# A change to a kernel

A Trainium2 kernel in raw Bass. Each change is traced through the code before it is run; then its result is given, and at the end why.

## The inputs

From the reference program:

~~~python
D_MODEL = 1024
BATCH = 1
SEQ = 512
DEPTH = 2
N_MIXERS = 2
N_CONV_LAYERS = (DEPTH + 1) // 2
N_ATTN_LAYERS = DEPTH // 2
CONV_WIDTH = 3
N_HEADS = 16
HEAD_DIM = D_MODEL // N_HEADS
GRID_W = 64
WIN_H_MAX = 8
WIN_W = 16
D_FF = 4 * D_MODEL
NORM_EPS = 1e-6
kernel_name = "hybrid_shortconv_natten2d_encoder"
_drawn_inputs = setup_inputs
def setup_inputs(seed: int = 0) -> dict:
    key = jax.random.key(seed)
    ks = jax.random.split(key, 16)
    d = D_MODEL
    f32 = jnp.float32
    nrm = lambda k, shp, s: jax.random.normal(k, shp, f32) * s
    return {
        "x": nrm(ks[0], (BATCH, SEQ, d), 1.0),
        "norm_mix": 1.0 + nrm(ks[1], (DEPTH, d), 0.05),
        "conv_w_in": nrm(ks[2], (N_CONV_LAYERS, d, 3 * d), d ** -0.5),
        "conv_w": nrm(ks[3], (N_CONV_LAYERS, CONV_WIDTH, d), CONV_WIDTH ** -0.5),
        "conv_w_out": nrm(ks[4], (N_CONV_LAYERS, d, d), d ** -0.5),
        "attn_w_qkv": nrm(ks[5], (N_ATTN_LAYERS, d, 3 * d), d ** -0.5),
        "attn_rpb": nrm(ks[6], (N_ATTN_LAYERS, N_HEADS, 2 * WIN_H_MAX - 1, 2 * WIN_W - 1), 0.5),
        "attn_w_o": nrm(ks[7], (N_ATTN_LAYERS, d, d), d ** -0.5),
        "norm_mlp": 1.0 + nrm(ks[8], (DEPTH, d), 0.05),
        "mlp_w_up": nrm(ks[9], (DEPTH, d, D_FF), d ** -0.5),
        "mlp_w_down": nrm(ks[10], (DEPTH, D_FF, d), D_FF ** -0.5),
        "norm_final": 1.0 + nrm(ks[11], (d,), 0.05),
    }
def setup_inputs(seed=0):
    import zlib
    import numpy as np
    out = dict(_drawn_inputs(seed))
    spreads = {}
    factors = {}
    for name, (base, spread) in spreads.items():
        noise = np.random.default_rng([zlib.crc32(name.encode()), seed]).standard_normal(out[name].shape)
        drawn = base * np.exp(spread * noise) if base else spread * noise
        out[name] = __import__('jax').numpy.asarray(drawn.astype(out[name].dtype))
    for name, factor in factors.items():
        out[name] = (out[name] * factor).astype(out[name].dtype)
    return out
~~~

## The kernel

This version passes the check below. Parts that the changes do not touch are left out, as marked.

~~~python
import concourse.bass as bass
from concourse import mybir
from contextlib import ExitStack
P = 128
D = 1024
SEQ = 512
KT = D // P
HEADS = 16
HD = D // HEADS
ROWS, GW, WIN = 8, 64, 16
CHUNKS = 4
EPS = 1e-6
# ... lines 13 to 19 left out
W_WO = W_QK + 16
W_MLP1 = W_WO + 14
W_END = W_MLP1 + MLP_UNITS
# ... lines 23 to 45 left out
def mlp_first(n, c):
    return (W_MLP1 if n else W_MLP0) + (22 + 28 * (c - 1) if c else 0)
# ... lines 48 to 93 left out
def ring_of(w):
    if w < W_OUT:
        return w
    for first, at in ((W_MLP0, W_OUT), (W_MLP1, W_OUT + 52)):
        if first <= w < first + 8:
            return at + w - first
    if W_V <= w < W_MLP1:
        return W_OUT + 8 + w - W_V
    return None
# ... lines 103 to 106 left out
def part_of(w):
    if W_V <= w < W_V + 16 and w - W_V not in (4, 5):
        at = w - W_V
        name = [p for p, first in V_UNIT.items() if first == at - at % 2][0]
        return 0, PART[name], at % 2
    if W_WO <= w < W_MLP1:
        return 1, PART[WO_ORDER[(w - W_WO) // 2]], (w - W_WO) % 2
    return None
UNIT_OF_RING = [w for w in range(W_END) if ring_of(w) is not None]
# ... lines 116 to 136 left out
def encoder(nc, x, x_tok, wave, weights, blocks, sevens, small, gains, rpb, out):
# ... lines 138 to 140 left out
    with ctx:
# ... lines 142 to 157 left out
        ones = sb("ones", [P, P])
        ident = sb("ident", [P, P])
        tok = sb("tok", [P, 5, 4])
        sqa = sb("sqa", [P, 4, 2, 4])
        nrm = sb("nrm", [P, 6, 4])
# ... lines 163 to 305 left out
        chain = sem("chain")
# ... lines 307 to 310 left out
        std_ready = sem("std_ready")
# ... lines 312 to 333 left out
        sq_acc = sem("sq_acc")
        rms_ready = sem("rms_ready")
# ... lines 336 to 380 left out
            return (y_in[role], 16 * q) if q else (y_first[role], 16)
        def source(w):
            r = ring_of(w)
            if r is not None:
                return raw_all[:, D * (r % 4):D * (r % 4 + 1)], raw_in[r % 4], 16 * (r // 4)
            q = [t for t in range(N_MATRIX) if MATRIX[t][0] <= w < MATRIX[t][0] + 14][0]
            pos, u = divmod(w - MATRIX[q][0], 2)
            name = MATRIX[q][1][pos]
            role, there, count = {"P1": ("Y11", *loaded(q, "Y11")), "P2": ("Y21", *loaded(q, "Y21")),
                                  "P3": ("Y22", *loaded(q, "Y22")), "P5": ("Y12", t_sum, 2 * q + 1),
                                  "P6": ("T2", t_sum, 2 * q + 2), "P7": ("Y11", t3_in, 16 * (q + 1)),
                                  "P4": ("Y21", t4_in, 16 * (q + 1))}[name]
            return room[ROOMS[q][role]][:, D * u:D * (u + 1)], there, count
        def a_place(n, half):
            return KT + 2 * KT * (n - 1) + KT * half
        def x_count(tc, pos):
            return {"P1": 4, "P2": 12, "P6": 15, "P5": 16}.get(order_of(tc)[pos], 13 + pos)
        def pos_of(tc, name):
            return order_of(tc).index(name)
        def block_count(tc, name):
            order = order_of(tc)
            return {"P4": 1, "P1": 2, "P5": 3, "P6": 4, "P2": 5, order[4]: 6}.get(name, 7)
        def block_source(tc, pos):
            return X_BLOCK[{"P1": "X11", "P2": "X12", "P4": "X22", "P5": "X22", "P7": "X21", "P6": "X11",
                            "P3": "X12"}[order_of(tc)[pos]]]
        block = ctx.enter_context(nc.Block())
        @block.sync
        def _(sp):
            sp.dma_start(par[:], small).then_inc(par_in, 16)
            for k in range(KT):
                sp.dma_start(xT[:, k, :], x[k]).then_inc(x_in[k], 16)
                if k:
                    sp.dma_start(raw_all[:, 4 * P * k:4 * P * (k + 1)], wave[k]).then_inc(first_in[k], 16)
            plain = [w for w in UNIT_OF_RING if part_of(w) is None]
            def ring_source(r):
                w = UNIT_OF_RING[r]
                if part_of(w) is None:
                    return weights[plain.index(w)]
                i, part, u = part_of(w)
                at = slice(D * u, D * u + D)
                return sevens[i, Y_ROLES.index(part)][:, at] if part in Y_ROLES else t_dram[i][int(part[1]) - 1][:, at]
            def load_ring(first, last):
                for r in range(first, last):
                    sp.wait_ge(w_split, UNIT_OF_RING[r - 4] + 1)
                    if UNIT_OF_RING[r] in (W_V, W_WO):
                        sp.wait_ge(t_made[0 if UNIT_OF_RING[r] == W_V else 1], 16 * 4)
                    sp.dma_start(raw_all[:, D * (r % 4):D * (r % 4 + 1)], ring_source(r)).then_inc(raw_in[r % 4], 16)
                    if r == 16:
                        sp.wait_ge(ssq_added, KT - 1)
                        for t in range(4):
                            sp.dma_start(xs[:, t, :], x_tok[t]).then_inc(xs_in, 16)
            def load_matrix(q, roles=LOAD_ORDER):
                before = {at: role for role, at in ROOMS[q - 1].items()}
                for role in roles:
                    was = before[ROOMS[q][role]]
                    if q == SEQ_ATTN:
                        sp.wait_ge(pv_done, 2 * KT)
                        sp.wait_ge(s_lo["S4"], 2)
                    elif was != "free":
                        sp.wait_ge(w_split, part_end(q - 1, LAST_USE[was]))
                    elif q in (2, SEQ_ATTN + 1):
                        sp.wait_ge(x_lo, 19 * by_unit(1 if q == 2 else CHUNKS + 1) + 16)
                    else:
                        sp.wait_ge(w_split, part_end(q - 2, "P4"))
                    if was == "T2" and q != SEQ_ATTN:
                        sp.wait_ge(t3_in, 16 * q)
                        sp.wait_ge(t4_in, 16 * q)
                    sp.dma_start(room[ROOMS[q][role]], blocks[q, Y_ROLES.index(role)]).then_inc(y_in[role], 16)
            load_ring(4, W_OUT + 4)
            load_matrix(1)
            load_ring(W_OUT + 4, W_OUT + 8)
# ... lines 452 to 458 stand in the diff
                load_ring(ends[i], ends[i + 1])
            for q in range(SEQ_ATTN + 1, N_MATRIX):
                load_matrix(q)
            sp.wait_ge(out_act, 1)
            sp.dma_start(out[1], xn[1]).then_inc(stored, 16)
            sp.wait_ge(out_act, 2)
            sp.dma_start(out[0], xn[0]).then_inc(stored, 16)
            sp.wait_ge(out_act, 3)
            sp.dma_start(out[2][:, 512:D], xn[2][:, 512:D]).then_inc(stored, 16)
            for t in (2, 3):
                sp.wait_ge(out_ready, t - 1)
                sp.dma_start(out[t][:, 0:512], xn[t][:, 0:512]).then_inc(stored, 16)
            sp.wait_ge(stored, 16 * 5)
        @block.gpsimd
        def _(pool):
            def add_sums(q):
                at = ROOMS[q]
                pool.wait_ge(t_sum, 2 * q + 2)
                pool.wait_ge(w_split, part_end(q, "P1"))
                pool.dma_start(room[at["Y11"]], room[at["T2"]], accum_op=ALU.add).then_inc(t3_in, 16)
                pool.wait_ge(w_split, part_end(q, "P2"))
                pool.dma_start(room[at["Y21"]], room[at["T2"]], accum_op=ALU.add).then_inc(t4_in, 16)
            def load_bias(j):
                if j > 1:
                    pool.wait_ge(s_free, 2 * (j - 1))
                pool.dma_start(head_bias[j % 2], bias_dram[:, 2 * j:2 * j + 2, :]).then_inc(bias_in[j % 2], 16)
            pool.memset(ones[:], 1.0).then_inc(const_ready, 1)
            pool.memset(ident[:], 0.0).then_inc(const_ready, 1)
            pool.wait_ge(const_ready, 2)
            pool.affine_select(out=ident[:], in_=ident[:], compare_op=ALU.not_equal, fill=1.0, base=0,
                               pattern=[[-1, P]], channel_multiplier=1).then_inc(const_ready, 1)
            pool.memset(zp, 0.0).then_inc(pad_zero, 1)
            pool.memset(sqa[:], 0.0).then_inc(sqa_zero, 1)
            pool.memset(masked, MASKED).then_inc(masks, 1)
            pool.wait_ge(ssq_added, KT - 1)
            for r in range(ROWS):
                pool.dma_start(rows_dram[:, r, :, :], rpb[:, :, 7 - r:15 - r]).then_inc(rows_in, 16)
            pool.wait_ge(masks, 1)
            for j in range(KT):
                pool.dma_start(bias_dram[:, 2 * j:2 * j + 2, :], masked.rearrange("p (h k) -> p h k", h=2)
                               ).then_inc(masked_out, 16)
            for role in LOAD_ORDER:
                pool.dma_start(room[ROOMS[0][role]], blocks[0, Y_ROLES.index(role)]).then_inc(y_first[role], 16)
            pool.dma_start(gb[:], gains).then_inc(gb_in, 16)
            pool.wait_ge(rows_in, 16 * ROWS)
            pool.wait_ge(masked_out, 16 * KT)
            for c in range(WIN):
                for blk in (0, 1, 3):
                    col = WIN * blk + c
                    start = min(max(col - WIN // 2, 0), GW - WIN)
                    at, first = start - KEYS[blk][0], start - col + WIN - 1
                    dst = bias_dram[8 * c:8 * c + 8, :, BIAS_AT[blk] + 8 * at:BIAS_AT[blk] + 8 * at + 128]
                    src = rows_dram[:, :, first:first + WIN, :].rearrange("h r c k -> r h (c k)")
                    pool.dma_start(dst, src).then_inc(tiles_in, 16)
            def negative_in(i, u):
                pool.dma_start(negated[2 * i + u], sevens[i, 3 * u]).then_inc(seven_in[2 * i + u], 16)
            def t_copies(i):
                for t, role in ((0, "Y12"), (2, "Y11"), (3, "Y21")):
                    pool.dma_start(t_dram[i][t], sevens[i, Y_ROLES.index(role)]).then_inc(t_copied, 16)
            def t1_made(i):
                pool.wait_ge(t_copied, 16 * 3 * (i + 1))
                pool.wait_ge(negatives, 2 * i + 1)
                pool.dma_start(t_dram[i][0], negated[2 * i], accum_op=ALU.add).then_inc(t_made[i], 16)
            def t2_stored(i):
                pool.wait_ge(negatives, 2 * i + 2)
                pool.dma_start(t_dram[i][1], negated[2 * i + 1]).then_inc(t_stored, 16)
            def t2_made(i):
                pool.wait_ge(t_stored, 16 * (i + 1))
                pool.wait_ge(t_made[i], 16)
                pool.dma_start(t_dram[i][1], t_dram[i][0], accum_op=ALU.add).then_inc(t_made[i], 16)
            def t34_made(i):
                pool.wait_ge(t_made[i], 16 * 2)
                for t in (2, 3):
                    pool.dma_start(t_dram[i][t], t_dram[i][1], accum_op=ALU.add).then_inc(t_made[i], 16)
            negative_in(0, 0)
            t_copies(0)
            t1_made(0)
            pool.wait_ge(t_made[0], 16)
            negative_in(0, 1)
            add_sums(0)
            t2_stored(0)
            t2_made(0)
# ... lines 541 to 550 stand in the diff
            load_bias(1)
            t1_made(1)
            t2_stored(1)
            t2_made(1)
            pool.memset(v_shift[3][HD:P, :], 0.0).then_inc(shift_zero, 1)
            pool.wait_ge(v_add, 4)
            for half in range(2):
                f = slice(512 * half, 512 * half + 512)
                for s in range(4):
                    if s:
                        pool.dma_start(v_shift[s - 1][HD:P, f], v_tile[s][0:HD, f]).then_inc(v_in[half], 16)
                    pool.dma_start(v_shift[s][0:HD, f], v_tile[s][HD:P, f]).then_inc(v_in[half], 16)
            t34_made(1)
            for j in range(2, KT):
                load_bias(j)
            for q in range(SEQ_ATTN, N_MATRIX):
                add_sums(q)
            last = N_SECOND - 1
            pool.wait_ge(gb_in, 16)
            pool.wait_ge(xb_lo, 7 * by_block(last) + 7)
            for t in range(2):
                pool.wait_ge(adds, adds_after(last, "P2") - 1 + t)
                pool.tensor_tensor(xg[t][:, 0:512], xs[:, t, 0:512], gb[:, 0:512], ALU.mult).then_inc(xg_ready, 1)
            pool.wait_ge(adds, adds_after(last, "P3"))
            pool.wait_ge(rms_ready, 7)
            for t in (1, 0):
                pool.tensor_tensor(xg[t][:, 512:D], xs[:, t, 512:D], gb[:, 512:D], ALU.mult).then_inc(xg_ready, 1)
            for t in range(2):
                pool.wait_ge(adds, adds_after(last, "P7") - 3 + t)
                pool.tensor_tensor(xw[t], xs[:, 2 + t, 512:D], gb[:, 512:D], ALU.mult).then_inc(xw_ready, 1)
        @block.tensor
        def _(pe):
            def three(dst, sh, sl, mh, ml, start, stop, again=False):
                nc.tensor.matmul(dst, sh, mh, start=start, stop=False, skip_group_check=again)
                nc.tensor.matmul(dst, sh, ml, start=False, stop=False, skip_group_check=again)
                return nc.tensor.matmul(dst, sl, mh, start=False, stop=stop, skip_group_check=again)
            def unit(w, b, half=None, ready=None, ks=range(KT)):
                wh, wl = first_form(wh_all, w), first_form(wl_all, w)
                cols = slice(0, SEQ) if half is None else slice(256 * half, 256 * half + 256)
                pe.wait_ge(w_split, w + 1)
                for k in ks:
                    if ready is not None:
                        pe.wait_ge(a_ready, ready + max(k + 1, 2))
                    last = three(bank[b][:, cols], wh[:, k, :], wl[:, k, :], a_h[:, k, cols], a_l[:, k, cols],
                                 k == 0, k == KT - 1, half is not None)
                if half != 0 and KT - 1 in ks:
                    last.then_inc(unit_done, 1)
            def transposes(n, half):
                for t in range(2):
                    pe.wait_ge(xn_odd if t else xn_even, 2 * (n - 1) + half + 1)
                    for k in range(KT):
                        b = norm_banks(n, half)[k // 2]
                        at = 256 * (k % 2) + P * t
                        last = nc.tensor.transpose(bank[b][:, at:at + P], xn[2 * half + t][:, P * k:P * k + P], ident[:])
                        if t and k % 2:
                            last.then_inc(tr_done, 1)
            def second(tc):
                order = order_of(tc)
                for pos, name in enumerate(order):
                    w = second_first(tc) + 2 * pos
                    b = first_bank(tc, name)
                    if name == "P1":
                        pe.wait_ge(adds, adds_before(tc))
                        if tc == 0:
                            pe.wait_ge(h_ready, 6)
                        elif tc in BY_UNIT:
                            pe.wait_ge(relu_done, 8 * (by_unit(tc) - 1) + 6)
                        else:
                            pe.wait_ge(c_sum, 3 * by_block(tc) + 1)
                    if name == "P5" and tc == 0:
                        pe.wait_ge(h_ready, 8)
                    if name == "P5" and tc not in BY_UNIT:
# ... lines 623 to 789 left out
            for _ in range(11):
                nc.tensor.matmul(bank[5][:, 0:P], ones[:], ident[:], start=True, stop=True)
# ... lines 792 to 801 left out
            for k in range(1, KT):
# ... lines 803 to 814 left out
                if k == KT - 2:
                    pe.wait_ge(ssq_added, KT - 1)
                    for t in range(4):
                        last = nc.tensor.matmul(sums[:, t:t + 1], ssq[:, P * t:P * t + P], ones[:, 0:1],
# ... lines 819 to 821 left out
            nc.tensor.matmul(spread[:], ones[:], diag, start=True, stop=True).then_inc(spread_done, 1)
# ... lines 823 to 899 left out
            pe.wait_ge(w_split, W_MLP1)
# ... lines 901 to 909 left out
        def _(act):
# ... lines 911 to 938 left out
            def root(n, half):
                act.wait_ge(var_ready, 1 + 2 * (n - 1) + half + 1)
                at = slice(2 * half, 2 * half + 2)
                nc.scalar.activation(nrm[:, 2, at], nrm[:, 1, at], ACT.Sqrt).then_inc(std_ready, 1)
            def normalised(n, t):
                act.wait_ge(rms_ready, 2 * (n - 1) + t // 2 + 1)
                nc.scalar.activation(xn[t], xs[:, t, :], ACT.Copy, scale=nrm[:, 5, t:t + 1]).then_inc(xn_even, 1)
            def last_root(t):
                act.wait_ge(var_ready, 9)
                act.wait_ge(sq_acc, sum(SQ_PER) - 1 + t)
                nc.scalar.activation(nrm[:, 2, 2 + t:3 + t], sqa[:, 3, 0, 2 + t:3 + t], ACT.Sqrt, scale=1.0 / D,
                                     bias=nrm[:, 0, 2 + t:3 + t]).then_inc(std_ready, 1)
            def last_result(t):
                act.wait_ge(xw_ready, t + 1)
                act.wait_ge(rms_ready, 8 + t)
                nc.scalar.activation(xn[2 + t][:, 512:D], xw[t], ACT.Copy, scale=nrm[:, 5, 2 + t:3 + t]).then_inc(out_act, 1)
# ... lines 955 to 1013 left out
            def second(tc):
# ... lines 1015 to 1042 left out
                else:
                    act.wait_ge(xg_ready, 3)
                    act.wait_ge(rms_ready, 7)
                    nc.scalar.activation(xn[1], xg[1], ACT.Copy, scale=nrm[:, 5, 1:2]).then_inc(out_act, 1)
# ... lines 1047 to 1053 left out
                for t in range(2):
                    act.wait_ge(adds, adds_after(tc, "P7") + t + 1)
                    squares(n, 2 + t, 0)
                    if n == 4:
                        last_root(t)
                        if t == 0:
                            act.wait_ge(xg_ready, 4)
                            nc.scalar.activation(xn[0], xg[0], ACT.Copy, scale=nrm[:, 5, 0:1]).then_inc(out_act, 1)
# ... lines 1062 to 1093 left out
            nc.scalar.activation(tok[:, 4, :], ones[:, 0:4], ACT.Copy)
# ... lines 1095 to 1106 left out
            nc.scalar.activation(wh_all[:, 0, 0:512], raw_all[:, 0:512], ACT.Copy).then_inc(half_hi, 1)
            act.wait_ge(var_ready, 1)
            nc.scalar.activation(tok[:, 1, :], tok[:, 0, :], ACT.Sqrt).then_inc(std_ready, 1)
            act.wait_ge(unit_done, 1)
            nc.scalar.activation(wh_all[:, 0, 512:1024], raw_all[:, 512:1024], ACT.Copy).then_inc(w_hi, 1)
            for w in range(5, W_B + 4):
                hi(w)
            for m in range(KT):
                hi(W_B + m + 4)
                x_first(0, m)
                if m > 4:
                    x_sums(0, m - 5)
                if m == 3:
                    negate(0)
            second(0)
            mlp(0)
            def round_q(j):
                act.wait_ge(unit_done, qk_unit(j, 0) + 1)
                nc.scalar.activation(q_h, bank[q_bank(j)][:], ACT.Copy, scale=HD ** -0.5).then_inc(qk_hi, 1)
            def round_k(j):
                act.wait_ge(unit_done, qk_unit(j, 1) + 1)
                nc.scalar.activation(k_h, bank[k_bank(j)][:], ACT.Copy).then_inc(qk_hi, 1)
            def v_got(name, half, f):
                act.wait_ge(unit_done, W_V + V_UNIT[name] + 2)
                nc.scalar.activation(v_out(half, f), v_pair(name), ACT.Copy).then_inc(v_copy, 1)
            def v_round(i):
                act.wait_ge(v_sum, i + 1)
                nc.scalar.activation(v_part(("P5", "P6", "P3", "P7")[i], False), V_SUM[("S1", "S2", "S4", "S3")[i]],
                                     ACT.Copy).then_inc(v_hi, 1)
            hi(W_V + 5)
            v_got("P1", 0, 0)
            hi(W_V + 6)
            hi(W_V + 7)
            v_round(0)
            round_q(0)
            hi(W_V + 8)
            negate(2)
            round_k(0)
            hi(W_V + 9)
            negate(3)
            v_round(1)
            hi(W_V + 10)
            hi(W_V + 11)
            v_got("P4", 1, 0)
            v_round(2)
            hi(W_V + 12)
            hi(W_V + 13)
            v_got("P5", 1, 1)
            v_round(3)
            v_got("P6", 0, 1)
            hi(W_V + 14)
            hi(W_V + 15)
            for w in range(W_V + 16, W_V + 20):
                hi(w)
            for j in range(KT):
                def exps(half):
                    act.wait_ge(neg_ready, 2 * j + (half + 1))
                    for par_ in range(2):
                        for n in range(2):
                            t = prob[half][:, prob_at(half, par_, n)]
                            q = 2 * par_ + n
                            last = nc.scalar.activation(t, t, ACT.Exp, bias=stat[:, half, 1, q:q + 1],
                                                        accum_out=stat[:, half, 2, q:q + 1])
                    last.then_inc(exp_done, 1)
                def evacuate(half):
                    act.wait_ge(t_done, 2 * j + (half + 1))
                    nc.scalar.activation(probT[half][:, 0:512], tposed[0][:], ACT.Copy).then_inc(pt_ready, 1)
                def s3_round(k):
                    act.wait_ge(s3_ready, k + 1)
                    nc.scalar.activation(h_h[:, k, 0:256], s3_room[:, k, :], ACT.Copy).then_inc(s3_hi, 1)
                def s_round(name, ks):
                    nc.scalar.activation(s_part(name, False)[:, ks, :], s_raw[name][:, ks, :], ACT.Copy).then_inc(s_hi[name], 1)
# ... lines 1179 to 1184 stand in the diff
                hi(W_QK + 2 * j + 6)
                if 1 < j < 6:
                    s3_round(j - 2)
                evacuate(0)
                round_k(j + 1)
                evacuate(1)
                hi(W_QK + 2 * j + 7)
                act.wait_ge(pv_done, 2 * j + 2)
                if j < 4:
                    act.wait_ge(v_in[0], 16 * 7)
                    act.wait_ge(v_in[1], 16 * 7)
                    nc.scalar.activation(h_raw[:, j, :], attn_out[:], ACT.Copy).then_inc(raw_h, 1)
                    nc.scalar.activation(h_h[:, j, 256:512], attn_out[:, 256:512], ACT.Copy).then_inc(hh_hi, 1)
                else:
                    nc.scalar.activation(h_h[:, j, :], attn_out[:], ACT.Copy).then_inc(hh_hi, 1)
            hi(W_WO + 4)
            act.wait_ge(attn_free, 3)
            act.wait_ge(unit_done, W_WO)
            s_round("S2", slice(0, 3))
            evacuate(0)
            hi(W_WO + 5)
            s_round("S1", slice(0, 3))
            s_round("S4", slice(0, 3))
            hi(W_WO + 6)
            hi(W_WO + 7)
            evacuate(1)
            act.wait_ge(pv_done, 2 * KT - 1)
            nc.scalar.activation(h_h[:, KT - 1, 0:256], attn_out[:, 0:256], ACT.Copy).then_inc(hh_hi, 1)
            act.wait_ge(s2_last, 1)
            s_round("S2", slice(3, 4))
            s_round("S1", slice(3, 4))
            hi(W_WO + 8)
            act.wait_ge(pv_done, 2 * KT)
            nc.scalar.activation(h_h[:, KT - 1, 256:512], attn_last[:, 256:512], ACT.Copy).then_inc(hh_hi, 1)
            act.wait_ge(attn_free, 4)
            s_round("S4", slice(3, 4))
            for w in range(W_WO + 9, W_WO + 14):
                hi(w)
            act.wait_ge(adds, ADDS_WO + 12)
            squares(3, 0, None)
            squares(3, 1, None)
            root(3, 0)
            hi(W_WO + 14)
            normalised(3, 0)
            hi(W_WO + 15)
            a_round(3, 0)
            act.wait_ge(adds, ADDS_WO + 16)
            squares(3, 2, 0)
            squares(3, 3, 0)
            hi(W_WO + 16)
            for t in range(2):
                act.wait_ge(adds, ADDS_WO + 17 + t)
                squares(3, 2 + t, 1)
            root(3, 1)
            hi(W_WO + 17)
            normalised(3, 2)
            a_round(3, 1)
            mlp(1)
        @block.vector
        def _(dve):
            steps = [0]
            def link(instruction):
                steps[0] = steps[0] + 1
                instruction.then_inc(chain, 1)
                dve.wait_ge(chain, steps[0])
            def lo(w):
                if w >= W_END:
                    return
                s = w % SLOTS
                src, _, _ = source(w)
                dve.wait_ge(w_hi, w + 1)
# ... lines 1256 to 1297 left out
            def in_raw(i, name):
                link(nc.vector.tensor_tensor(sum_raw[i], u_part(name, False).bitcast(f32), u_part(name, True).bitcast(f32),
                                             ALU.add))
            def in_sums(n, i):
# ... lines 1302 to 1305 left out
                elif i == 1:
                    nc.vector.tensor_tensor(t1, t0, t1, ALU.add).then_inc(in_sum, 1)
                    link(nc.vector.tensor_tensor(t0, t0, u_part("P1", False).bitcast(f32), ALU.subtract))
# ... lines 1309 to 1341 left out
                elif i == 2:
                    dve.wait_ge(sb_ready, 4 * tb + 1)
                    nc.vector.tensor_tensor(x11, x11, x22, ALU.subtract).then_inc(sb_ready, 1)
                else:
                    dve.wait_ge(sb_ready, 4 * tb + 3)
                    nc.vector.tensor_tensor(x12, x12, x11, ALU.add).then_inc(sb_ready, 1)
            def up_seven(n, c):
                q, tb, tc = 7 * n + 2 * c, 3 * n + c - 1, 1 + CHUNKS * n + c
                first = MATRIX[q][0]
                for pos in range(7):
                    lo(first + 2 * pos + 3)
                    if c == 1 and pos == 0:
                        in_rest(n, 2)
                    if c == 1 and pos in (1, 2):
                        in_sums(n, 4 + pos)
                    if c == 1 and pos == 4:
                        in_rest(n, 3)
                    if pos == 5:
                        sums_of_y(q + 1, 1)
                    if pos == 6:
                        s_block(tc, 0)
                        s_block(tc, 1)
                        s_block(tc, 2)
                        x_block(tc, "P5")
                    if pos in (1, 4, 5):
                        dve.wait_ge(unit_done, first + 2 * pos + 2)
                        c_add(tb, {1: 0, 4: 1, 5: 2}[pos])
                    if pos == 3:
                        sums_of_y(q + 1, 0)
                    lo(first + 2 * pos + 4)
                    if pos == 2:
                        x_block(tc, "P4")
                    if pos == 5:
                        x_block(tc, "P1")
            def add(index, t, f, b):
                if index > 1:
                    dve.wait_ge(adds, index - 1)
                cols = slice(512 * f, 512 * f + 512)
                nc.vector.tensor_tensor(xs[:, t, cols], bank[b][:], xs[:, t, cols], ALU.add).then_inc(adds, 1)
            def evict(tc, pos):
                name = order_of(tc)[pos]
                if name == "P2" and tc not in ENDS:
                    return
                dve.wait_ge(unit_done, product_end(tc, pos))
                half, f = TARGET[name]
                b = FIRST_BANK[name]
                if tc not in ENDS:
                    before = adds_after(tc, name) - 2
                    if before > 0:
                        dve.wait_ge(adds, before)
                    dst = xs[:, 2 * half:2 * half + 2, 512 * f:512 * f + 512]
                    src = banks[:, 512 * b:512 * b + 1024].rearrange("p (t n) -> p t n", t=2)
                    nc.vector.tensor_tensor(dst, src, dst, ALU.add).then_inc(adds, 2)
                    return
                both = name == "P7"
                for t in range(2):
                    add(adds_after(tc, name) - (4 if both else 2) + t, 2 * half + t, f, b + t)
                if both:
                    for t in range(2):
                        add(adds_after(tc, name) - 2 + t, 2 + t, 0, b + t)
            def variance(n, half):
                before = sum(SQ_PER[:n - 1])
                if SQ_PER[n - 1] == 4:
                    dve.wait_ge(sq_acc, before + 2 * half + 2)
                else:
                    dve.wait_ge(sq_acc, before + (2 if half == 0 else 6))
                at = slice(2 * half, 2 * half + 2)
                link(nc.vector.tensor_tensor(nrm[:, 0, at], sqa[:, n - 1, 0, at], sqa[:, n - 1, 1, at], ALU.add))
                nc.vector.tensor_scalar(nrm[:, 1, at], nrm[:, 0, at], 1.0 / D, EPS, ALU.mult, ALU.add).then_inc(var_ready, 1)
            def last_variance(t):
                dve.wait_ge(var_ready, 9)
                dve.wait_ge(sq_acc, sum(SQ_PER) - 1 + t)
# ... lines 1414 to 1421 stand in the diff
                link(nc.vector.scalar_tensor_tensor(out=nrm[:, 4, at], in0=nrm[:, 4, at], scalar=-0.5, in1=nrm[:, 1, at],
                                                    op0=ALU.mult, op1=ALU.mult))
# ... lines 1424 to 1429 stand in the diff
                dve.wait_ge(gb_in, 16)
                nc.vector.scalar_tensor_tensor(out=xn[t][:, f], in0=xs[:, t, f], scalar=nrm[:, 5, t:t + 1], in1=gb[:, f],
                                               op0=ALU.mult, op1=ALU.mult).then_inc(out_ready, 1)
            def a_rest(n, half):
                at = slice(256 * half, 256 * half + 256)
                for k in range(KT):
                    dve.wait_ge(a_hi, a_place(n, half) + (k | 1) + 1)
                    src = bank[norm_banks(n, half)[k // 2]][:, 256 * (k % 2):256 * (k % 2) + 256]
                    nc.vector.scalar_tensor_tensor(out=a_l[:, k, at], in0=src, scalar=gain(n, k),
                                                   in1=a_h[:, k, at].bitcast(f32), op0=ALU.mult,
                                                   op1=ALU.subtract).then_inc(a_ready, 1)
            def second(tc):
                first, n = second_first(tc), {0: 1, CHUNKS: 2, 2 * CHUNKS: 4}.get(tc)
                order = order_of(tc)
                for pos in range(7 if n is None else 5):
                    lo(first + 2 * pos + 3)
                    if tc in BY_UNIT:
                        if pos == 0:
                            x_sums(tc, 3)
                        if tc and pos in (2, 3):
                            in_sums((tc - 1) // CHUNKS, pos + 1)
                    elif pos == 0:
                        x_block(tc, "P6")
                    elif pos == 1:
                        x_block(tc, "P2")
                        s_block(tc, 3)
                    elif pos < 4:
                        x_block(tc, order[pos + 2])
                    if pos == 5:
                        sums_of_y(seq_of(tc) + 1, 1)
                    evict(tc, pos)
                    if pos == (4 if tc in BY_UNIT else 3) and n is None:
                        sums_of_y(seq_of(tc) + 1, 0)
                    lo(first + 2 * pos + 4)
                    if tc in BY_UNIT:
                        if 1 <= pos < 3:
                            x_rest(tc, pos + 3)
                        if pos == pos_of(tc, "P6") + 1:
                            x_rest(tc, 6)
                if n is None:
                    return
                at = adds_after(tc, "P7")
                if n == 4:
                    lo(first + 13)
                variance(n, 0)
                if n < 4:
                    lo(first + 13)
                inverse_rms(n, 0)
                if n == 4:
                    evict(tc, 5)
                    dve.wait_ge(tile_done, 4)
                    add(at, 2, 0, 2)
# ... lines 1482 to 1493 stand in the diff
                lo(first + 14)
                evict(tc, 5)
                a_rest(n, 0)
                lo(first + 15)
                dve.wait_ge(tile_done, n)
                add(at, 2, 0, 2)
                dve.wait_ge(unit_done, first + 14)
                add(at + 1, 3, 0, 3)
                lo(first + 16)
                variance(n, 1)
                inverse_rms(n, 1)
                normalised(n, 3)
                lo(first + 17)
                if n == 2:
                    lo(first + 18)
                a_rest(n, 1)
            def mlp(n):
                tc = 1 + CHUNKS * n
                for m in range(KT):
                    w = up_unit(n, m)
                    dve.wait_ge(unit_done, w + 1)
                    if m:
                        lo(w + 3)
                    if 0 < m < 3:
                        sums_of_y(seq_of(tc), m - 1)
                    if m < 4:
                        x_first(tc, m)
                    else:
                        sums_of_x(tc, m)
                    if m > 4:
                        x_sums(tc, m - 5)
                    if m > 2:
                        in_sums(n, m - 3) if m < 6 else in_rest(n, m - 6)
                second(tc)
                for c in range(1, CHUNKS):
                    up_seven(n, c)
                    second(tc + c)
            def scaled(w, b, dst):
                dve.wait_ge(unit_done, w + 1)
                nc.vector.tensor_tensor(dst, bank[b][:], rstd, ALU.mult).then_inc(taken, 1)
            dve.wait_ge(par_in, 16)
            def add_square(k):
                dve.wait_ge(sq_done, k + 1)
                if k >= 4:
                    dve.wait_ge(ssq_added, k - 3)
                nc.vector.tensor_tensor(sqx[:, k % 2, :], sqx[:, k % 2, :], sqx[:, k, :], ALU.add).then_inc(ssq_added, 1)
            dve.wait_ge(piece_hi, 1)
            nc.vector.tensor_tensor(wave_l[:, :, 0, :], stage(0), wave_h[:, :, 0, :].bitcast(f32), ALU.subtract
                                    ).then_inc(piece_split, 1)
            for k in range(KT):
                dve.wait_ge(a_hi, k + 1)
                nc.vector.scalar_tensor_tensor(out=a_l[:, k, :], in0=xT[:, k, :], scalar=gain(0, k),
                                               in1=a_h[:, k, :].bitcast(f32), op0=ALU.mult,
                                               op1=ALU.subtract).then_inc(a_ready, 1)
                if k:
                    if k < 4:
                        dve.wait_ge(piece_hi, k + 1)
                    else:
                        dve.wait_ge(w_hi, k - 3)
                    nc.vector.tensor_tensor(wave_l[:, :, k, :], stage(k), wave_h[:, :, k, :].bitcast(f32), ALU.subtract
                                            ).then_inc(piece_split if k < 4 else w_split, 1)
                if k >= 3:
                    add_square(k - 1)
            add_square(KT - 1)
            dve.wait_ge(ssq_added, KT - 2)
            nc.vector.tensor_tensor(ssq, sqx[:, 0, :], sqx[:, 1, :], ALU.add).then_inc(ssq_added, 1)
            dve.wait_ge(half_hi, 1)
            nc.vector.tensor_tensor(wl_all[:, 0, 0:512], raw_all[:, 0:512], wh_all[:, 0, 0:512].bitcast(f32), ALU.subtract)
            dve.wait_ge(ssq_done, 1)
            nc.vector.tensor_scalar(tok[:, 0, :], sums, 1.0 / D, EPS, ALU.mult, ALU.add).then_inc(var_ready, 1)
            dve.wait_ge(std_ready, 1)
            link(nc.vector.reciprocal(tok[:, 2, :], tok[:, 1, :]))
            link(nc.vector.tensor_tensor(tok[:, 3, :], tok[:, 2, :], tok[:, 2, :], ALU.mult))
            link(nc.vector.scalar_tensor_tensor(out=tok[:, 3, :], in0=tok[:, 3, :], scalar=-0.5,
                                                in1=tok[:, 0, :], op0=ALU.mult, op1=ALU.mult))
            link(nc.vector.scalar_tensor_tensor(out=tok[:, 3, :], in0=tok[:, 3, :], scalar=1.5,
                                                in1=tok[:, 2, :], op0=ALU.add, op1=ALU.mult))
            for t in range(4):
                last = nc.vector.tensor_scalar(diag[:, P * t:P * t + P], ident[:], tok[:, 3, t:t + 1], None, ALU.mult)
# ... lines 1573 to 1580 left out
            for m in range(KT):
# ... lines 1582 to 1593 left out
                link(nc.vector.tensor_tensor(zp[:, 8:520], ev[0], ev[1], ALU.mult))
                nc.vector.tensor_copy(zp[:, 1:8], zp[:, 512:519])
                link(nc.vector.tensor_copy(zp[:, 520:527], zp[:, 9:16]))
                link(nc.vector.tensor_scalar(ev2[0], zp[:, 0:512], tap(0, m), None, ALU.mult))
                link(nc.vector.scalar_tensor_tensor(out=ev2[1], in0=zp[:, 8:520], scalar=tap(1, m),
                                                    in1=ev2[0], op0=ALU.mult, op1=ALU.add))
                link(nc.vector.scalar_tensor_tensor(out=ev2[0], in0=zp[:, 16:528], scalar=tap(2, m),
                                                    in1=ev2[1], op0=ALU.mult, op1=ALU.add))
                link(nc.vector.tensor_tensor(hraw[:, m, :], ev2[0], rstd, ALU.mult))
            dve.wait_ge(masked_out, 16 * KT)
            for m in range(KT):
                w = W_B + m
                dve.wait_ge(unit_done, w + 1)
                nc.vector.tensor_tensor(hraw[:, m, :], bank[w % 4][:], hraw[:, m, :], ALU.mult).then_inc(h_ready, 1)
# ... lines 1608 to 1619 left out
            def soft_scores(half, j):
# ... lines 1621 to 1634 left out
                nc.vector.tensor_scalar(stat[:, half, 1, :], stat[:, half, 0, :], -1.0, None,
                                        ALU.mult).then_inc(neg_ready, 1)
            def normalise(half, j):
                done = 2 * j + (half + 1)
                dve.wait_ge(exp_done, done)
                nc.vector.reciprocal(stat[:, half, 3, :], stat[:, half, 2, :]).then_inc(inv_ready, 1)
                dve.wait_ge(inv_ready, done)
                for par_ in range(2):
                    for n in range(2):
                        t = prob[half][:, prob_at(half, par_, n)]
                        q = 2 * par_ + n
                        last = nc.vector.tensor_scalar(t, t, stat[:, half, 3, q:q + 1], None, ALU.mult)
# ... lines 1647 to 1650 left out
            def take_q(j):
                dve.wait_ge(qk_hi, 2 * j + 1)
                nc.vector.scalar_tensor_tensor(out=q_l, in0=bank[q_bank(j)][:], scalar=HD ** -0.5, in1=q_h.bitcast(f32),
                                               op0=ALU.mult, op1=ALU.subtract).then_inc(taken, 1)
# ... lines 1655 to 1662 left out
            def x_raw(i, name):
                link(nc.vector.tensor_tensor(v_raw[i], x_quarter(name, False).bitcast(f32),
# ... lines 1665 to 1708 left out
            def s1_sum(k):
                link(nc.vector.tensor_tensor(s_raw["S1"][:, k, :], attn_out[:, 0:256], s_raw["S1"][:, k, :], ALU.add))
# ... lines 1711 to 1725 left out
            def input_sums(j):
# ... lines 1727 to 1733 left out
                else:
                    h_rest(j, slice(0, 512))
                    s1_sum(j - 4)
                    link(s2_sum(j - 4))
# ... lines 1738 to 1812 left out
            inverse_rms(3, 0)
# ... lines 1814 to 1822 left out
            dve.wait_ge(unit_done, W_MLP1)
# ... lines 1824 to 1826 left out
            inverse_rms(3, 1)
# ... lines 1828 to 1880 left out
~~~

## The check

Each version is built for the chip and then run in the instruction-level simulator with its race detector on. The run must end, and the outputs must be finite and agree with the reference within bounds. A version can fail by a data race, a semaphore race, a deadlock, NaN or inf, wrong values, a read of memory that it has not written, or a refusal by the build. The simulator fills memory that was never written with NaN and refuses most reads of bytes that still belong to an earlier tile. The race detector takes semaphore waits and drains, with what follows from them, as order. Queue order serves between TensorE's matmuls and transposes, except in the row-tile case below; on another engine it does not order a compute instruction's write after an earlier compute instruction's read, whatever the distance. It also counts as data races, when nothing orders them, two engines on one PSUM bank and 32-partition quadrant, reads included; two matmuls from different row tiles of one tiling mode into one bank and quadrant; and two Pool instructions in which different Q7 cores both read or both write the same 16 partitions, the cores being counted from each operand's start partition. A wait on an engine's compute instruction covers its earlier compute instructions. Most reads of SBUF or PSUM bytes last written under another tensor's name are refused, padding included.

## Change 1, to the kernel above

~~~diff
--- before.py
+++ after.py
@@ -452,7 +452,7 @@
             for q in range(2, SEQ_ATTN):
                 load_matrix(q)
             sp.wait_ge(unit_done, MATRIX[SEQ_ATTN - 1][0])
-            ends = [ring_of(W_MLP1) + i for i in (-2, 0, 1, 3, 8)]
+            ends = [ring_of(W_MLP1) + i for i in (0, 1, 2, 3, 8)]
             load_ring(W_OUT + 8, ends[0])
             for i, role in enumerate(LOAD_ORDER):
                 load_matrix(SEQ_ATTN, (role,))
@@ -541,10 +541,11 @@
             t34_made(0)
             for q in range(1, SEQ_ATTN):
                 add_sums(q)
+                if q == 1:
+                    t_copies(1)
             pool.wait_ge(w_split, second_first(CHUNKS) + 14)
             negative_in(1, 0)
             negative_in(1, 1)
-            t_copies(1)
             pool.wait_ge(tiles_in, 16 * 3 * WIN)
             pool.wait_ge(tr_done, 16)
             load_bias(0)
@@ -1179,6 +1180,7 @@
                 exps(0)
                 exps(1)
                 if j == KT - 1:
+                    nc.scalar.activation(tok[:, 4, :], ones[:, 0:4], ACT.Sqrt)
                     break
                 act.wait_ge(s_done, 2 * j + 2)
                 round_q(j + 1)
@@ -1414,8 +1416,9 @@
                 at = slice(2 + t, 3 + t)
                 link(nc.vector.scalar_tensor_tensor(out=nrm[:, 1, at], in0=sqa[:, 3, 0, at], scalar=1.0 / D,
                                                     in1=nrm[:, 0, at], op0=ALU.mult, op1=ALU.add))
-            def inverse_rms(n, half, at=None):
-                at = at or slice(2 * half, 2 * half + 2)
+                link(nc.vector.tensor_scalar(nrm[:, 4, at], nrm[:, 1, at], -0.5, None, ALU.mult))
+            def inverse_rms(n, half):
+                at = slice(2 * half, 2 * half + 2)
                 dve.wait_ge(std_ready, 1 + 2 * (n - 1) + half + 1)
                 link(nc.vector.reciprocal(nrm[:, 3, at], nrm[:, 2, at]))
                 link(nc.vector.tensor_tensor(nrm[:, 4, at], nrm[:, 3, at], nrm[:, 3, at], ALU.mult))
@@ -1424,6 +1427,15 @@
                 nc.vector.scalar_tensor_tensor(out=nrm[:, 5, at], in0=nrm[:, 4, at], scalar=1.5, in1=nrm[:, 3, at],
                                                op0=ALU.add, op1=ALU.mult).then_inc(rms_ready, 1)
                 dve.wait_ge(rms_ready, 2 * (n - 1) + half + 1)
+            def last_inverse(t):
+                at = slice(2 + t, 3 + t)
+                dve.wait_ge(std_ready, 9 + t)
+                link(nc.vector.reciprocal(nrm[:, 3, at], nrm[:, 2, at]))
+                link(nc.vector.scalar_tensor_tensor(out=nrm[:, 4, at], in0=nrm[:, 3, at], scalar=nrm[:, 3, at],
+                                                    in1=nrm[:, 4, at], op0=ALU.mult, op1=ALU.mult))
+                nc.vector.scalar_tensor_tensor(out=nrm[:, 5, at], in0=nrm[:, 4, at], scalar=1.5, in1=nrm[:, 3, at],
+                                               op0=ALU.add, op1=ALU.mult).then_inc(rms_ready, 1)
+                dve.wait_ge(rms_ready, 8 + t)
             def normalised(n, t):
                 nc.vector.tensor_scalar(xn[t], xs[:, t, :], nrm[:, 5, t:t + 1], None, ALU.mult).then_inc(xn_odd, 1)
             def result(t, f=slice(0, D)):
@@ -1482,12 +1494,12 @@
                     dve.wait_ge(sq_acc, sum(SQ_PER) - 2)
                     nc.vector.tensor_scalar(nrm[:, 0, 2:4], sqa[:, 3, 1, 2:4], 1.0 / D, EPS, ALU.mult, ALU.add).then_inc(var_ready, 1)
                     last_variance(0)
-                    inverse_rms(n, 1, slice(2, 3))
+                    last_inverse(0)
                     dve.wait_ge(unit_done, first + 14)
                     add(at + 1, 3, 0, 3)
                     result(2, slice(0, 512))
                     last_variance(1)
-                    inverse_rms(n, 2, slice(3, 4))
+                    last_inverse(1)
                     result(3, slice(0, 512))
                     return
                 normalised(n, 1)
~~~

### Trace

1. The diff, hunk by hunk.
 - (a) `ends` offsets on the sync queue go from (-2,0,1,3,8) to (0,1,2,3,8). It touches ring loads into `raw_all`, `raw_in`, the rooms and `y_in`.
 - (b) `t_copies(1)` on the Pool queue moves up to just after `add_sums(1)`. It touches `t_dram[1]` and `t_copied`.
 - (c) ScalarE gains a Sqrt from `ones[:, 0:4]` into `tok[:, 4, :]` at j = 7, after `exps(1)`.
 - (d) `last_variance` gains a linked write of `nrm[:, 4, at]`, and `inverse_rms` loses its `at` argument.
 - (e) New `last_inverse(t)`, using `std_ready`, `chain`, `rms_ready` and `nrm` rows 2 to 5.
 - (f) The two final calls now use `last_inverse(0)` and `last_inverse(1)`.

2. Hunk (a), the numbers. `ring_of(W_MLP1)` is W_OUT+52. `W_V <= w < W_MLP1` maps to W_OUT+8+w-W_V, so the last attention unit, W_WO+13, has ring W_OUT+51. Before, rings up to W_OUT+49 came first, then the first role, then 50 and 51, second role, 52, third role, 53 and 54, fourth role, 55 to 59. Now everything up to 51 comes first, then role, 52, role, 53, role, 54, role, 55 to 59. Each ring is still loaded once and in rising order; the final stop at +8 is unchanged.

3. Can the sync queue now hang? Rings 50 and 51 wait for `w_split` at the unit four rings back plus one: W_WO+8+1 and W_WO+9+1. ScalarE's `hi(W_WO + 8)` needs `s2_last` and the PV work, `hi(W_WO + 9)` also follows `pv_done` 16. Their sources are all ring units, since W_WO to W_MLP1 is wholly in the ring, so none needs the SEQ_ATTN matrix. The matrix loads themselves wait for `pv_done` 2*KT = 16 and `s_lo["S4"]` 2, both produced by attention work that never reads those rooms' new contents. Ring 52 waits for unit W_WO+10, ring 53 for W_WO+11, ring 54 for W_WO+12; all precede any MLP1 unit. Rings 55 to 59 come behind the fourth role, as before. The loads moved earlier cannot wait on the ones moved later, so no cycle forms.

4. Does anything lose protection when rings 50 and 51 no longer stand behind the first role's waits? The load writes slot r % 4 of `raw_all`. The previous tenant of that slot is ring r-4, and its last reader is `lo`, whose increment of `w_split` is exactly what `sp.wait_ge(w_split, UNIT_OF_RING[r - 4] + 1)` waits for. ScalarE's `hi` read is covered too, because `lo` waits for `w_hi` at w+1 before it reads. The matrix roles' own waits sit inside `load_matrix` and still travel with each role. The printed code gives these slots no other tenant; the line closes it.

5. Do the DMA counters stay unambiguous? `raw_in[r % 4]` gains 16 per load, and successive loads on one counter are separated by the consumption of the former through `w_split`. The Trainium skill's page "DMA: Bandwidth & Descriptors" warns that two DMAs in flight on one semaphore can fill each other's count; that does not arise here, as each is waited for before the next starts. `y_in[role]` is one counter per role, with unchanged order.

6. Hunk (b). On `t_copied`: `t_copies(0)` gives 48, and `t1_made(0)` waits for 48 on the Pool queue. That wait stands before `t34_made(0)` and the q loop. Could the second set of three copies meet the wait for 48? They are issued behind it on the same queue, so no. `t1_made(1)` then waits for 96, the total of all six copies, and still stands after the new place. The loop starts at q = 1 and SEQ_ATTN exceeds 2 (sync runs `range(2, SEQ_ATTN)` and special-cases q = 2), so the copies run exactly once.

7. Data in (b). The copies write `t_dram[1][0]`, `[2]` and `[3]` from `sevens[1, ...]`, a kernel input. Users of `t_dram[1]` are `t1_made(1)` after 96, `t2_stored(1)` into `[1]`, `t2_made(1)` after `t_made[1]` 16, `t34_made(1)` after 32, and the ring after `t_made[1]` 64. All accumulates come after the copies have landed. `t_dram[0]`, which the ring reads, is another index. The removed position carried no wait of its own that other lines borrowed: `negative_in(1, ...)` keeps its `w_split` wait in front. The declaration of `t_dram` is left out, and printed uses treat i as a separate set.

8. Hunk (c). Is `ones` written, and is the output row free? Pool memsets `ones` at the start, and the same read `nc.scalar.activation(tok[:, 4, :], ones[:, 0:4], ACT.Copy)` is already made by ScalarE early on. Nothing printed writes `ones` later. In `tok`, VectorE uses rows 0 to 3 only; row 4 has no printed reader. The second write of row 4 comes after the first Copy, and many ScalarE increments and returning waits lie between (for example `act.wait_ge(unit_done, 1)` and later waits fed by `w_hi`), which orders them. The output is [P, 4] and the input is [P, 4], fp32 SBUF, legal on ScalarE; the value is sqrt(1) = 1. The `exps(1)` increment `exp_done` is on its own last instruction, already issued. The table switch does not disturb Exp: this is the last trip, and no Exp is printed after it.

9. Hunks (d) and (e), arithmetic, for t = 0. `last_variance(0)` links nrm1 = v in column 2, then nrm4 = -0.5·v. The link on nrm1 makes its read ordered. `last_inverse(0)`: nrm3 = r; nrm4 = (r·r)·(-0.5v); nrm5 = (nrm4 + 1.5)·r. The old form was nrm4 = r·r, then (nrm4·-0.5)·v, and the same last line. The results agree apart from nothing worse than rounding, as the factor -0.5 is exact. For t = 1 the slice is 3:4.

10. Counters in (e). Old waits with n = 4 were `std_ready` 1+6+half+1, giving 9 and 10 for half 1 and 2; new `9 + t` gives 9 and 10. Old `rms_ready` waits were 8 and 9; new `8 + t` matches, and ScalarE's `last_result` waits for `8 + t` as well. `chain` gets four links per t in both versions: one plus three before, two plus two now.

11. Hazards on nrm4. Could the new early write in columns 2 and 3 hit a pending read? The last readers are the nrm5 instructions of the previous norm, each followed by a VectorE wait on `rms_ready`. `inverse_rms(4, 0)` uses columns 0:2. ScalarE's `last_root` reads `sqa` and nrm0 and writes nrm2, never nrm4. The [P, 1] scalar `nrm[:, 3, at]` is read after the reciprocal's link, which meets the stale-scalar warning on the skill's VectorE page. All operands start at partition 0, so the quadrant hazard is absent. Printed calls of `inverse_rms` elsewhere pass two arguments.

12. Weighing. No step leads to a failure. The riskiest new access is the earlier overwrite of the ring slots by loads 50 and 51, closed by `sp.wait_ge(w_split, UNIT_OF_RING[r - 4] + 1)`; next is the early write of nrm4, closed by the `rms_ready` waits. What remains is hidden aliasing in declarations left out. The forecast is that the version passes.

Verdict before the run: it passes the check (chance of passing: 92 in 100).

### Result

The version passed the check.

## Why change 1 passed

A near version failed with a data race:

~~~text
RaceCondition: Single-core race (core 0)
READ(nrm) without proper synchronization with prior op WRITE(nrm) which is Activation instruction #741, but this READ is only synchronized with Activation instructions through #740.
Prior Instruction I-9263 : ACT Activation wait:S[sq_acc]>=23 out=[dt.float32@nrm_set+10:[[24, 128], [1, 1]]] in=[dt.float32@sqa_set+26:[[32, 128], [1, 1]], dt.float32@nrm_set+2:[[24, 128], [1, 1]], 0.0009765625, 0] func=ActivationFunctionType.Sqrt  update:S[std_ready]++1
Current Instruction I-11543 : DVE Reciprocal wait:S[std_ready]>=8 out=[dt.float32@nrm_set+14:[[24, 128], [1, 1]]] in=[dt.float32@nrm_set+10:[[24, 128], [1, 1]]]  update:S[chain]++1
~~~

From that version to this one:

~~~diff
--- before.py
+++ after.py
@@ -1430,5 +1430,5 @@
             def last_inverse(t):
                 at = slice(2 + t, 3 + t)
-                dve.wait_ge(std_ready, 8 + t)
+                dve.wait_ge(std_ready, 9 + t)
                 link(nc.vector.reciprocal(nrm[:, 3, at], nrm[:, 2, at]))
                 link(nc.vector.scalar_tensor_tensor(out=nrm[:, 4, at], in0=nrm[:, 3, at], scalar=nrm[:, 3, at],
~~~

The easiest place to break is the threshold in `last_inverse`. `std_ready` counts every square root except the one that hunk (c) adds, which carries no increment. The `tok` root gives 1, `root(n, half)` for norms 1 to 3 gives six more (7), and the first half of norm 4 gives 8. Then `last_root(0)` gives 9 and `last_root(1)` gives 10. `dve.wait_ge(std_ready, 9 + t)` therefore names exactly the root that writes column 2 + t of `nrm[:, 2, ...]`.

The near version waited for `8 + t`. For t = 0 that value is already met by norm 4's first root, which `inverse_rms(n, 0)` had waited for. The message shows the result. I-9263, the Sqrt waiting for `sq_acc` 23, writes `nrm_set+10` (row 2, column 2) and increments `std_ready`. I-11543, the Reciprocal, waits only for 8 and reads the same word, synchronised only through Activation #740 while the writer is #741.

The rule behind the message: where no drain orders the two, a read of what another engine's compute instruction wrote must be covered by a wait, or a chain of waits, that the increment of the writer or of a later compute instruction on its engine is needed to meet. On a chip, VectorE and ScalarE are independent, so the Reciprocal could read the old value there (not run).

The other new value, -0.5·v in `nrm[:, 4, at]`, is linked before `last_inverse` reads it. Its earlier readers are closed by the `rms_ready` waits.

The trace in hindsight. Step 10 decided it: waits of 9 and 10 are right. It matched them to the old formula; counting the roots (1 + 6 + 1, then one each) gives the same values.

Step 4 is false in "The printed code gives these slots no other tenant": the `wave[k]` loads fill `raw_all` columns 512 to 4095 for k = 1 to 7, inside the four slots. VectorE splits those pieces before its `lo` calls, and the last four splits are themselves counted in `w_split`, so the counts that the moved late rings wait for come after them.

Steps 7 and 12 left hidden aliasing open, and step 8 argued from waits partly in left-out lines; the pass settles these for the simulator only.

To carry over. When a helper with a computed semaphore threshold is split or rewritten, count every increment up to the producer of the exact column read, and check that the threshold cannot be met one increment early.
